# Splitting the pairwise level matmuls of the HGRN recurrence into half-height column tiles on TensorE

A Trainium2 kernel in raw Bass, reviewed for correctness before it was run.

## The reference

~~~python
import jax, jax.numpy as jnp
from jax import lax
import numpy as np
D_MODEL = 2048
BATCH = 1
SEQ = 256
DEPTH = 2
N_MIXERS = 2
HGRN_EXPAND = 128
HGRN_HEADS = D_MODEL // HGRN_EXPAND
HGRN_F_DIM = HGRN_HEADS * HGRN_EXPAND
HGRN_I_DIM = D_MODEL
HGRN_HEAD_I = HGRN_I_DIM // HGRN_HEADS
CHUNK = 64
CONV_WIDTH = 3
D_FF = 5632
EPS = 1e-6
N_HGRN = (DEPTH + 1) // 2
N_SC = DEPTH // 2
kernel_name = "hgrn2_shortconv_interleaved_trunk"
def rms_norm(x, w):
    x32 = x.astype(jnp.float32)
    y = x32 * lax.rsqrt(jnp.mean(x32 * x32, axis=-1, keepdims=True) + EPS)
    return (y * w.astype(jnp.float32)).astype(x.dtype)
def causal_dwconv(u, w):
    K = w.shape[0]
    T = u.shape[1]
    up = jnp.pad(u, ((0, 0), (K - 1, 0), (0, 0)))
    return sum(up[:, k:k + T] * w[k] for k in range(K))
def chunked_gated_recurrence(q, k, v, logf):
    B, T, H, dk = q.shape
    dv = v.shape[-1]
    n = T // CHUNK
    def to_chunks(a):
        return a.reshape(B, n, CHUNK, H, a.shape[-1]).transpose(1, 0, 3, 2, 4)
    causal = jnp.tril(jnp.ones((CHUNK, CHUNK), dtype=bool))
    def step(S, inp):
        qc, kc, vc, gc = inp
        b = jnp.cumsum(gc, axis=2)
        rel = b[:, :, :, None, :] - b[:, :, None, :, :]
        rel = jnp.where(causal[:, :, None], rel, -jnp.inf)
        A = jnp.einsum('bhtd,bhsd,bhtsd->bhts', qc, kc, jnp.exp(rel))
        o = jnp.einsum('bhts,bhsv->bhtv', A, vc) + jnp.einsum('bhtd,bhdv->bhtv', qc * jnp.exp(b), S)
        b_last = b[:, :, -1:, :]
        S = jnp.exp(b_last[:, :, 0, :])[..., None] * S + jnp.einsum(
            'bhsd,bhsv->bhdv', kc * jnp.exp(b_last - b), vc)
        return S, o
    S0 = jnp.zeros((B, H, dk, dv), jnp.float32)
    _, o = lax.scan(step, S0, (to_chunks(q), to_chunks(k), to_chunks(v), to_chunks(logf)))
    return o.transpose(1, 0, 3, 2, 4).reshape(B, T, H * dv)
def hgrn2_mixer(xn, w_in, lb, out_gain, w_out):
    B, T, _ = xn.shape
    proj = xn @ w_in
    q, fr, v, g = jnp.split(proj, [HGRN_F_DIM, 2 * HGRN_F_DIM, 2 * HGRN_F_DIM + HGRN_I_DIM], axis=-1)
    q = jax.nn.silu(q.astype(jnp.float32)) * (HGRN_EXPAND ** -0.5)
    f = lb + (1.0 - lb) * jax.nn.sigmoid(fr.astype(jnp.float32))
    k = 1.0 - f
    logf = jnp.log(f)
    def heads(a, d):
        return a.reshape(B, T, HGRN_HEADS, d).astype(jnp.float32)
    o = chunked_gated_recurrence(heads(q, HGRN_EXPAND), heads(k, HGRN_EXPAND),
                                 heads(v, HGRN_HEAD_I), heads(logf, HGRN_EXPAND))
    o = rms_norm(o, out_gain) * jax.nn.silu(g.astype(jnp.float32))
    return (o @ w_out.astype(jnp.float32)).astype(xn.dtype)
def short_conv_mixer(xn, w_in, conv_w, w_out):
    proj = xn @ w_in
    gb, gc, h = jnp.split(proj, 3, axis=-1)
    y = gb * causal_dwconv(gc * h, conv_w)
    return y @ w_out
def conv_glu_ffn(xn, w_up, conv_w, w_down):
    u = causal_dwconv(xn @ w_up, conv_w)
    gate, val = jnp.split(u, 2, axis=-1)
    return (jax.nn.silu(gate) * val) @ w_down
def setup_inputs(seed: int = 0) -> dict:
    key = jax.random.key(seed)
    ks = jax.random.split(key, 16)
    f32 = jnp.float32
    def w(k, shape, fan_in):
        return jax.random.normal(k, shape, f32) * (fan_in ** -0.5)
    def gain(k, shape):
        return 1.0 + 0.02 * jax.random.normal(k, shape, f32)
    return {
        "x": jax.random.normal(ks[0], (BATCH, SEQ, D_MODEL), f32),
        "norm_mix": gain(ks[1], (DEPTH, D_MODEL)),
        "norm_ffn": gain(ks[2], (DEPTH, D_MODEL)),
        "hgrn_w_in": w(ks[3], (N_HGRN, D_MODEL, 2 * HGRN_F_DIM + 2 * HGRN_I_DIM), D_MODEL),
        "hgrn_lb_table": 0.1 * jax.random.normal(ks[4], (DEPTH + 1, HGRN_F_DIM), f32),
        "hgrn_out_norm": gain(ks[5], (N_HGRN, HGRN_I_DIM)),
        "hgrn_w_out": w(ks[6], (N_HGRN, HGRN_I_DIM, D_MODEL), HGRN_I_DIM),
        "sc_w_in": w(ks[7], (N_SC, D_MODEL, 3 * D_MODEL), D_MODEL),
        "sc_conv": w(ks[8], (N_SC, CONV_WIDTH, D_MODEL), CONV_WIDTH),
        "sc_w_out": w(ks[9], (N_SC, D_MODEL, D_MODEL), D_MODEL),
        "ffn_w_up": w(ks[10], (DEPTH, D_MODEL, 2 * D_FF), D_MODEL),
        "ffn_conv": w(ks[11], (DEPTH, CONV_WIDTH, 2 * D_FF), CONV_WIDTH),
        "ffn_w_down": w(ks[12], (DEPTH, D_FF, D_MODEL), D_FF),
        "final_norm": gain(ks[13], (D_MODEL,)),
    }
def reference(x, norm_mix, norm_ffn, hgrn_w_in, hgrn_lb_table, hgrn_out_norm, hgrn_w_out,
              sc_w_in, sc_conv, sc_w_out, ffn_w_up, ffn_conv, ffn_w_down, final_norm):
    lb_all = jnp.cumsum(jax.nn.softmax(hgrn_lb_table.astype(jnp.float32), axis=0), axis=0)
    h = x
    for i in range(DEPTH):
        j = i // N_MIXERS
        xn = rms_norm(h, norm_mix[i])
        if i % N_MIXERS == 0:
            mix = hgrn2_mixer(xn, hgrn_w_in[j], lb_all[i], hgrn_out_norm[j], hgrn_w_out[j])
        else:
            mix = short_conv_mixer(xn, sc_w_in[j], sc_conv[j], sc_w_out[j])
        h = h + mix.astype(h.dtype)
        h = h + conv_glu_ffn(rms_norm(h, norm_ffn[i]), ffn_w_up[i], ffn_conv[i], ffn_w_down[i]).astype(h.dtype)
    return rms_norm(h, final_norm)
_drawn_inputs = setup_inputs
def setup_inputs(seed=0):
    import zlib
    import numpy as np
    out = dict(_drawn_inputs(seed))
    spreads = {}
    factors = {'hgrn_lb_table': 7.612, 'hgrn_out_norm': 3.49, 'final_norm': 7.726, 'norm_ffn': 5.137}
    for name, (base, spread) in spreads.items():
        noise = np.random.default_rng([zlib.crc32(name.encode()), seed]).standard_normal(out[name].shape)
        drawn = base * np.exp(spread * noise) if base else spread * noise
        out[name] = __import__('jax').numpy.asarray(drawn.astype(out[name].dtype))
    for name, factor in factors.items():
        out[name] = (out[name] * factor).astype(out[name].dtype)
    return out
~~~

## The kernel before

This version passed the check below.

Parts that the change does not touch are left out, as marked.

~~~python
from contextlib import ExitStack
import concourse.bass as bass
from concourse import mybir
F32 = mybir.dt.float32
F32R = mybir.dt.float32r
U8 = mybir.dt.uint8
ALU = mybir.AluOpType
ACT = mybir.ActivationFunctionType
P = 128
D = 2048
T = 256
FF = 5632
TAPS = 3
EPS = 1e-6
DT = D // P
FT = FF // P
HEADS = 16
TG = 4
GC = TG * P
KC = 2
KW = 4
TW = 2
GW = TW * P
RING = 4
STAGES = 2
SETS = 2
RUN = 2
LEVELS = [1, 2, 4, 8, 16, 32, 64, 128]
HALF = P // 2
MASKS = (2 + len(LEVELS) - 1) * P
NORM_MIX, NORM_FFN, LB, OUT_NORM = 0, 2 * DT, 4 * DT, 7 * DT
SC_CONV = 8 * DT
FFN_CONV = SC_CONV + TAPS * DT
FFN_ROWS = 2 * TAPS * 2 * FT
PARS = FFN_CONV + FFN_ROWS
class Phase:
    def __init__(self, before, n, groups, k_tiles, scales=0, corrects=True, parts=2, wide_group=None):
        self.n, self.groups, self.cpg, self.parts = n, groups, k_tiles // KC, parts
        self.cpi, self.api = groups * self.cpg, groups * parts
# ... lines 40 to 47 left out
    def wide(self, g):
        return self.parts == 1 or g == self.wide_group
    def steps(self, first, g):
        if self.wide(g):
            order = [(0, k) for k in range(self.cpg)]
# ... lines 53 to 64 left out
V_GROUP = 2
PAIR_SPLIT, OWN_PRODUCT, OWN_HIGH, OWN_LOW = 1, 9, 10, 12
HGRN_IN = Phase(None, 4, 4, DT, scales=3, wide_group=V_GROUP)
HGRN_OUT = Phase(HGRN_IN, 2, 2, DT)
UP0 = Phase(HGRN_OUT, 11, 2, DT, scales=2)
DOWN0 = Phase(UP0, 2, 2, FT, corrects=False, parts=1)
SC_IN = Phase(DOWN0, 2, 6, DT, scales=6)
SC_OUT = Phase(SC_IN, 2, 2, DT, corrects=False)
UP1 = Phase(SC_OUT, 11, 2, DT, scales=2)
DOWN1 = Phase(UP1, 2, 2, FT, corrects=False, parts=1)
CHUNKS = DOWN1.c0 + DOWN1.n * DOWN1.cpi
X_LOADED_BEFORE = {1: 1, 3: 2, 4: 3}
LATE_PARAMETERS_BEFORE = 7
X_BEFORE_SPLIT = {0: 0, 1: 1, 3: 2}
X_LATE_AT, X_LATE = 0, 3
BOUND_AT = 1
SQUARES_AT = [1, 3, 4, 5]
SQUARES_BY = [4, 8, 16, 24, 32]
S_RS_HGRN = 0
WARM = 16
S_HGRN = S_RS_HGRN + 1
LEVEL, OUTPUT = range(2)
PLAN = [(3, LEVEL, 0), (5, LEVEL, 1), (6, LEVEL, 2), (8, LEVEL, 3), (10, LEVEL, 4),
        (12, LEVEL, 5), (13, LEVEL, 6), (14, LEVEL, -1), (15, LEVEL, 7), (17, OUTPUT, 0)]
LEAD = 2
HGRN_STAGES = len(PLAN)
RS_AT = 6
LATE_RS_AT = 8
S_RS_OUT = S_HGRN + HGRN_STAGES * HGRN_IN.n
S_RS_UP0 = S_RS_OUT + 1
S_DOWN = S_RS_UP0 + 1
S_RS_SC = S_DOWN + DT // TG
S_RS_UP1, S_H = S_RS_SC + 1, S_RS_SC + 2
QUARTER = P // 4
TURN_H_AT = [3, 6, 17, 24]
MOVE_H_AT = [12, 20, 28, 36]
def loop(e, phase, body, peel_last=False):
    body(0, True)
    end = phase.n - peel_last
    if end > 2:
# ... lines 105 to 110 left out
def trunk(nc, x, parameters, hgrn_w_in, hgrn_w_out, sc_w_in, sc_w_out, ffn_w_up, ffn_w_down, final_norm, identity,
          level_masks, out):
    with ExitStack() as ctx:
        def sb(name, shape, dt=F32):
            return ctx.enter_context(nc.sbuf_tensor(name, shape, dt))
        def sem(name):
            return ctx.enter_context(nc.semaphore(name))
        with nc.sbuf_tensor("act", [P, FT, 2, T], F32R) as act:
# ... lines 119 to 121 left out
        def scratch(name, shape, dt=F32):
            return scratch_at.enter_context(nc.sbuf_tensor(name, shape, dt))
# ... lines 124 to 126 left out
        kh = scratch("kh", [P, TG, T])
        ql = scratch("ql", [P, 2, TG, P])
        kl = scratch("kl", [P, 2, TG, P])
        vt = scratch("vt", [P, TG, 2, P])
        a_diag = scratch("a_diag", [P, TG, 2, P])
# ... lines 132 to 162 left out
        acc = ctx.enter_context(nc.psum_tensor("acc", [P, SETS, TW, 2 * T], F32))
        side = ctx.enter_context(nc.psum_tensor("side", [P, STAGES, TG * T], F32))
# ... lines 165 to 222 left out
        def by_feature(t):
            return t.rearrange("p (a j f) -> p j a f", a=4, f=QUARTER)
        def features(t):
            return t.rearrange("p (j a f) -> p j a f", a=4, f=QUARTER)
        y_tok = h[:].rearrange("p j t -> p (j t)").rearrange("p (b n) -> p b n", b=T // P)
        block = ctx.enter_context(nc.Block())
# ... lines 229 to 241 left out
        def _(sp):
            def move_h(m, a, q):
                src = turned_to[m % 2][a * QUARTER:(a + 1) * QUARTER].rearrange("p (b q n) -> p b q n", q=4, n=P)
                first = m * GC + a * P
                sp.dma_start(h_tok[q * QUARTER:(q + 1) * QUARTER, :, first:first + P], src[:, :, q, :]) \
                    .then_inc(h_moved[m % 2], 16)
            def stream(phase, w, column):
                def body(i, first):
                    for g in range(phase.groups):
                        for kk, (part, k, _, _) in enumerate(phase.steps(first, g)):
                            c = phase.c0 + g * phase.cpg + kk
                            if first and phase is HGRN_IN and g == 0 and kk in X_LOADED_BEFORE:
# ... lines 254 to 281 left out
            sp.dma_start(h[:, 0:TW, :], x[:, 0:TW, :]).then_inc(first_x_loaded, 16)
            stream(HGRN_IN, hgrn_w_in[0], lambda i, g: i * GC + [D, 0, 2 * D, 3 * D][g])
            stream(HGRN_OUT, hgrn_w_out[0], lambda i, g: i * (2 * GC) + g * GC)
            stream(UP0, ffn_w_up[0], lambda i, g: i * GC + g * FF)
            stream(DOWN0, ffn_w_down[0], lambda i, g: i * (2 * GC) + g * GC)
            stream(SC_IN, sc_w_in[0], lambda i, g: i * (2 * GC) + (g // 3) * GC + [D, 2 * D, 0][g % 3])
            stream(SC_OUT, sc_w_out[0], lambda i, g: i * (2 * GC) + g * GC)
            stream(UP1, ffn_w_up[1], lambda i, g: i * GC + g * FF)
            stream(DOWN1, ffn_w_down[1], lambda i, g: i * (2 * GC) + g * GC)
            y = out[0].rearrange("(b p) n -> p b n", p=P)
            for b in range(T // P):
# ... lines 293 to 304 left out
        def _(act_e):
# ... lines 306 to 323 left out
            def phase_of(phase, pieces, peel_last=False, ahead=None):
                def body(i, first):
                    for g in range(phase.groups):
                        for kk, (part, _, _, ends) in enumerate(phase.steps(first, g)):
                            if ahead:
                                ahead(i, g, kk)
# ... lines 330 to 358 left out
            def residual_phase(phase, r0, weight, rs_n=None, carry=None):
                def pieces(i, first, g, kk):
                    if carry and first:
                        carry(g, kk)
                    if rs_n is not None and first and (g, kk) == (0, RS_AT):
                        root(rs_n)
                    part, _, _, ends = phase.steps(first, g)[kk]
                    tile = i * (2 * TG) + g * TG
                    if rs_n is not None and kk == phase.cpg - 1:
# ... lines 368 to 426 left out
            def gates_and_products(i, g, kk):
# ... lines 428 to 431 left out
                if n == PAIR_SPLIT:
                    act_e.wait_ge(product_ready, at(i, 2, 1))
                    nc.scalar.activation(pair_parts[:, 0], kl[:, 0].rearrange("p j t -> p (j t)"), ACT.Copy) \
                        .then_inc(product_hi_ready, 1)
                if n == OWN_HIGH:
# ... lines 437 to 439 left out
            phase_of(HGRN_IN, hgrn, ahead=gates_and_products)
            residual_phase(HGRN_OUT, 0, NORM_FFN, rs_n=1, carry=lambda g, kk: output_steps(HGRN_IN.n - 1, g, kk))
            up_phase(UP0, 0, 2)
            def turned_residual(n):
# ... lines 444 to 482 left out
            def finish(b):
# ... lines 484 to 490 left out
                for n in range(2):
                    act_e.wait_ge(y_scaled, 2 * b + n + 1)
                    act_e.dma_start(out[0].rearrange("(b p) n -> p b n", p=P)[:, b, n * GC:(n + 1) * GC],
                                    y_tok[:, b, n * GC:(n + 1) * GC]).then_inc(y_stored, 16)
            phase_of(DOWN1, final, peel_last=True)
        @block.vector
        def _(dve):
# ... lines 498 to 508 left out
            def phase_of(phase, pieces, peel_last=False, ahead=None, into=None):
                def body(i, first):
                    links[2] = 0
                    for g in range(phase.groups):
                        for kk, (part, _, _, ends) in enumerate(phase.steps(first, g)):
                            c = phase.c0 + g * phase.cpg + kk
                            last = isinstance(i, int) and i * phase.cpi + c + RING >= CHUNKS
# ... lines 516 to 599 left out
            def residual_phase(phase, r0, sq0, weight, rs_n=None, rs_stage=None, ahead=None):
                carry = carried.pop() if carried else None
                def pieces(i, first, g, kk):
                    if carry and first:
                        carry(g, kk)
                    if rs_n is not None and first and (g, kk) == (0, RS_AT):
                        rms(rs_n, rs_stage)
                    part, _, _, ends = phase.steps(first, g)[kk]
                    tile = i * (2 * TG) + g * TG
                    r, sq = (n0 + g * phase.parts for n0 in (r0, sq0))
# ... lines 610 to 618 left out
                    elif rs_n is None and ends:
# ... lines 620 to 627 left out
                        normed(i, phase, r, sq, part, tile, weight)
                phase_of(phase, pieces, ahead=ahead, into=lambda g: tb)
            def up_phase(phase, n, rs_n, rs_stage, conv):
                late_links = 7
# ... lines 632 to 655 left out
                def pieces(i, first, g, kk):
# ... lines 657 to 662 left out
                    if (g, kk) == (1, 0):
                        await_scaled(i, phase, 0)
                        convolve(lambda ins: link(ins, i), ta, conv + i * TG, 2 * FT, (0, 1))
                    if (g, kk) == (1, 1):
                        convolve(lambda ins: link(ins, i), ta, conv + i * TG, 2 * FT, (2, 3)).then_inc(conv_ready, 1)
                phase_of(phase, pieces, into=lambda g: pad[:, :, TAPS - 1:])
                late[0] += late_links * phase.n
                carried.append(lambda g, kk: late_steps(phase.n - 1, g, kk))
            def lower_bound():
                table = par[:, LB:LB + 3 * HEADS].rearrange("p (r h) -> p r h", r=3)
# ... lines 673 to 704 left out
            def level_operands(i, m):
                n = LEVELS[m]
                await_mark(i)
                pre, su = halves(fpre[:], n), halves(suf[:], n)
                buf = m % 2
                q_to = ql[:, buf].rearrange("p j (w n) -> p (j w) n", n=n)
                if n == 1:
                    link(v.tensor_tensor(q_to, halves(qh[:], n)[:, :, 1], pre[:, :, 1], ALU.mult), i)
                    v.tensor_tensor(kl[:, buf].rearrange("p j (w n) -> p (j w) n", n=n), q_to, halves(kh[:], n)[:, :, 0],
                                    ALU.mult).then_inc(product_ready, 1)
                    v.memset(su[:, :, 1], 1.0)
# ... lines 716 to 718 left out
                if n == P:
                    v.tensor_tensor(kl[:, buf], kh[:, :, 0:P], suf[:, :, 0:P], ALU.mult).then_inc(qk_ready, 1)
                    return
                k_to = kl[:, buf].rearrange("p j (w z n) -> p j w z n", z=2, n=n)
                for b in range(T // P):
                    o = v.tensor_tensor(k_to[:, :, :, b], keys(kh, b, n), keys(suf, b, n), ALU.mult)
                o.then_inc(qk_ready, 1)
                dve.wait_ge(qk_ready, at(i, len(LEVELS), m + 1))
                shape = [P, TG * T // (2 * n), n]
                mark(v.tensor_tensor(su[:, :, 0], su[:, :, 0], pre[:, :, 1, n - 1:n].to_broadcast(shape), ALU.mult))
# ... lines 729 to 732 left out
            def prefixes(i, m):
                n = LEVELS[m]
                pre = halves(fpre[:], n)
                shape = [P, TG * T // (2 * n), n]
                await_mark(i)
                mark(v.tensor_tensor(pre[:, :, 1], pre[:, :, 1], pre[:, :, 0, n - 1:n].to_broadcast(shape), ALU.mult))
            def take_stage(i, stage):
# ... lines 740 to 742 left out
                if m < 0:
                    mask = masks[:, None, 0:T].to_broadcast([P, TG, T])
                    o = v.copy_predicated(a_diag[:].rearrange("p j b t -> p j (b t)"), mask,
                                          src.rearrange("p (j t) -> p j t", j=TG))
                elif LEVELS[m] < P:
                    n = LEVELS[m]
                    at_mask = T + m * P
                    mask = masks[:, at_mask:at_mask + P].rearrange("p (w n) -> p w n", n=n)
# ... lines 751 to 830 left out
            def levels(i, first, g, kk):
# ... lines 832 to 835 left out
                if n == 0:
                    dve.wait_ge(gate_sig, at(i, 3, 2))
                    v.scalar_tensor_tensor(out=qh[:], in0=ta[:], scalar=float(P) ** -0.5, in1=tb[:],
                                           op0=ALU.mult, op1=ALU.mult).then_inc(qk_ready, 1)
                    dve.wait_ge(qk_ready, at(i, len(LEVELS), 1))
                    level_operands(i, 0)
                if n == PAIR_SPLIT:
                    product_low_parts(i, 0, kl[:, 0], pair_parts)
                if n == OWN_LOW:
                    product_low_parts(i, 1, tb[:], own_parts)
# ... lines 846 to 849 left out
                for after, what, m in PLAN:
                    if what == LEVEL and 0 <= m < len(LEVELS) - 1 and n == (after - LEAD + 1 if m else 1):
                        prefixes(i, m)
                for after, what, m in PLAN:
                    if what == LEVEL and m > 0 and n == after - LEAD:
                        level_operands(i, m)
                for stage in done:
                    take_stage(i, stage)
            phase_of(HGRN_IN, hgrn, ahead=levels, into=lambda g: ta)
            late[0] += 4 * HGRN_IN.n
            carried.append(lambda g, kk: output_sums(HGRN_IN.n - 1, g, kk))
            def last_output(i, first, g, kk):
                if first:
# ... lines 863 to 884 left out
            def sc(i, first, g, kk):
# ... lines 886 to 890 left out
                if g % 3 == 2 and kk == 0:
                    link(convolve(lambda ins: link(ins, i), tb, SC_CONV + tile, DT), i)
                if kk != last:
                    return
# ... lines 895 to 901 left out
                else:
# ... lines 903 to 905 left out
                    split_act(i, tile, tb[:])
            phase_of(SC_IN, sc, into=lambda g: pad[:, :, TAPS - 1:] if g % 3 == 1 else ta)
            residual_phase(SC_OUT, 16, 24, NORM_FFN + DT)
            up_phase(UP1, UP0.n, 4, S_RS_UP1, FFN_CONV + TAPS * 2 * FT)
            carry = carried.pop()
            def final(i, first, g, kk):
# ... lines 912 to 915 left out
                if first and g * DOWN1.cpg + kk in TURN_H_AT:
# ... lines 917 to 921 left out
                    v.transpose(turned_to[m % 2],
                                h[:, m * TG:(m + 1) * TG, :].rearrange("p j (b n) -> p b j n", n=QUARTER)).then_inc(h_turned, 1)
                if (n, kk) == (DT // TG - 1, RING):
                    dve.wait_ge(sq_tok_ready, n * (T // P))
# ... lines 926 to 947 left out
                                    ALU.mult) \
                        .then_inc(y_ready, 1)
            def add_down(g, b, cols):
                v.tensor_tensor(by_feature(h_tok[:, b, cols]), by_feature(h_tok[:, b, cols]), features(acc[:, g % SETS, b, :]),
                                ALU.add) \
                    .then_inc(sum_ready, 1)
            def finish(n, g, b, cols):
                if b == 0:
                    dve.wait_ge(first_block_done, 1)
                else:
                    dve.wait_ge(hi_used, CHUNKS + RING)
                v.tensor_tensor(features(y_tok[:, b, cols]), by_feature(h_tok[:, b, cols]),
                                features(acc[:, g % SETS, b, :]), ALU.add).then_inc(sum_ready, 1)
                dve.wait_ge(sq_tok_ready, n * (T // P) + b + 1)
                v.scalar_tensor_tensor(out=std[:, b:b + 1], in0=sq_tok[:, n, b:b + 1], scalar=1.0 / D,
                                       in1=sq_part[:, b:b + 1], op0=ALU.mult, op1=ALU.add).then_inc(var_ready, 1)
                dve.wait_ge(std_ready, 6 + b)
                v.reciprocal(rs[:, b:b + 1], std[:, b:b + 1]).then_inc(y_scale, 1)
                dve.wait_ge(y_scale, b + 1)
                dve.wait_ge(y_ready, n * (T // P))
                y = y_tok[:, b, 2 * GC:3 * GC]
                v.tensor_scalar(y, y, rs[:, b:b + 1], None, ALU.mult).then_inc(y_tok_ready, 1)
                v.scalar_tensor_tensor(out=y_tok[:, b, cols], in0=y_tok[:, b, cols], scalar=rs[:, b:b + 1],
                                       in1=final_w[:, cols], op0=ALU.mult, op1=ALU.mult).then_inc(y_last_ready, 1)
            phase_of(DOWN1, final, True)
        @block.tensor
        def _(pe):
            mm = nc.tensor.matmul
            def stage(s, steps, i=0, per=0):
                pe.wait_ge(stage_free, at(i, per, s + 1))
                for step in steps:
                    o = step(side[:, s % STAGES])
                o.then_inc(stage_done, 1)
            def turn(src, column, n=P):
                return lambda to: nc.tensor.transpose(to[:, column:column + n], src, ident[0:n, 0:n])
            def token_sums(column):
                blocks = (sq_acc[:, :, 0:P], sq_mirror[:])
                return [lambda to, b=b, j=j: mm(to[:, column + b:column + b + 1], blocks[b][:, j],
                                                ones[:, 0:1], start=(j == 0), stop=(j == 1))
                        for b in range(T // P) for j in range(2)]
            def sum_squares(n, s, tokens_too=False):
                pe.wait_ge(sq_sum, SQUARES_BY[n])
                stage(s, [lambda to, j=j: mm(to[:, 0:T], ones[:], sq_acc[:, j, :], start=(j == 0), stop=(j == 1))
                          for j in range(2)] + (token_sums(T) if tokens_too else []))
            def feature_highs(to, c, src, k, begin, second_half=None):
                w = w_parts[:, c % RING]
                for q in range(KW):
                    if second_half and q == KW // 2:
                        second_half()
                    for j in range(TW):
                        o = mm(to[:, j, :], w[:, q, 0, j * P:(j + 1) * P],
                               src[:, k * KW + q, :, :].rearrange("p n t -> p (n t)"), start=begin and q == 0,
                               stop=False, skip_group_check=True)
                o.then_inc(hi_used, 1)
            def feature_lows(to, c, src, k, end):
                w = w_parts[:, c % RING]
                for q in range(KW):
                    for j in range(TW):
                        o = mm(to[:, j, T:], w[:, q, 1, j * P:(j + 1) * P], src[:, k * KW + q, 0, :], start=False,
                               stop=end and q == KW - 1, skip_group_check=True)
                o.then_inc(lo_used, 1)
            def x_block(src, t, n, b):
                return x_mirror[:, t, n] if b else src[:, t, n, 0:P]
            def value_highs(c, b, src, k, begin):
                w = w_parts[:, c % RING]
                for q in range(KC):
                    for n in range(2):
                        o = mm(acc[:, b, 0, :], x_block(src, k * KC + q, n, b), w[:, 2 * q:2 * q + 2, 0, :],
                               start=begin and q == 0 and n == 0, stop=False)
                return o
            def value_lows(c, b, src, k, end):
                w = w_parts[:, c % RING]
                for q in range(KC):
                    o = mm(acc[:, b, 0, :], x_block(src, k * KC + q, 0, b), w[:, 2 * q:2 * q + 2, 1, :],
                           start=False, stop=end and q == KC - 1)
                return o
            def value_run(i, first, src, chunks, between):
                for b in range(T // P):
                    for c, k, begin, end in chunks:
                        if begin:
                            pe.wait_ge(acc_free, at(i, HGRN_IN.api, V_GROUP * HGRN_IN.parts + b + 1))
                        if b == 0:
                            pe.wait_ge(hi_ready, at(i, HGRN_IN.cpi, c + 1))
                        elif first:
                            pe.wait_ge(mirror_ready, k * KC // TG + 1)
                        high = value_highs(c, b, src, k, begin)
                        if b:
                            high.then_inc(hi_used, 1)
                            value_lows(c, b, src, k, end).then_inc(lo_used, 1)
                            between(c)
                    if b == 0:
                        for c, k, begin, end in chunks:
                            pe.wait_ge(lo_ready, at(i, HGRN_IN.cpi, c + 1 + RING))
                            low = value_lows(c, b, src, k, end)
                            if end:
                                low.then_inc(first_values_done, 1)
            def wide_tokens(to, c, src, k, begin, end, blocks=range(T // P)):
                w = w_parts[:, c % RING]
                for q in range(KC):
                    t = k * KC + q
                    hi, lo = (w[:, 2 * q:2 * q + 2, n, :] for n in range(2))
                    for b in blocks:
                        x_hi, x_lo = (src[:, t, n, b * P:(b + 1) * P] for n in range(2))
                        bank = to[:, b, :]
                        mm(bank, x_hi, hi, start=begin and q == 0, stop=False)
                        low = mm(bank, x_hi, lo, start=False, stop=False)
                        high = mm(bank, x_lo, hi, start=False, stop=end and q == KC - 1)
                return low, high
            def last_chunks(to, c0, src, steps):
                for b in range(T // P):
                    for n, (_, k, begin, end) in enumerate(steps):
                        if b == 0:
                            pe.wait_ge(hi_ready, c0 + n + 1)
                            pe.wait_ge(lo_ready, c0 + n + 1 + RING)
                        low, high = wide_tokens(to, c0 + n, src, k, begin, end, [b])
                        if b:
                            low.then_inc(lo_used, 1)
                            high.then_inc(hi_used, 1)
                        elif end:
                            high.then_inc(first_block_done, 1)
            def await_second_half():
                pe.wait_ge(xn_ready, 2)
                pe.wait_ge(hi_ready, 1)
            def phase_of(phase, src, ready, ready0, per=1, rs=None, pieces=None, carry=None, rs_at=(0, RS_AT)):
                def between(i, first, g, kk):
                    if carry and first:
                        carry(g, kk)
                    if first and rs and (g, kk) == rs_at:
                        sum_squares(*rs)
                    if pieces:
                        pieces(i, first, g, kk)
                def body(i, first):
                    for g in range(phase.groups):
                        seen = 0
                        steps = phase.steps(first, g)
                        ends_here = phase is DOWN1 and i == DOWN1.n - 1 and g == DOWN1.groups - 1
                        for run in phase.runs(first, g, phase.cpg - RING * ends_here):
                            if g == phase.wide_group:
                                c0 = phase.c0 + g * phase.cpg
                                value_run(i, first, src, [(c0 + kk, *steps[kk][1:]) for kk in run],
                                          lambda c: between(i, first, g, c - c0))
                                continue
                            chunks = []
                            for kk in run:
                                part, k, begin, end = steps[kk]
                                c = phase.c0 + g * phase.cpg + kk
                                a = g * phase.parts + part
                                if begin:
                                    pe.wait_ge(acc_free, at(i, phase.api, phase.a0 + a + 1))
                                need = k + 1 if phase.parts == 2 else k * KC // TG + 1
                                halves = first and c == 0
                                if halves:
                                    pe.wait_ge(xn_ready, 1)
                                    pe.wait_ge(first_rows_ready, 1)
                                    seen = need
                                elif first and g == 0 and need > seen:
                                    pe.wait_ge(ready, ready0 + need * per)
                                    seen = need
                                if not halves:
                                    pe.wait_ge(hi_ready, at(i, phase.cpi, c + 1))
                                to = acc[:, a % SETS]
                                if phase.parts == 1:
                                    pe.wait_ge(lo_ready, at(i, phase.cpi, c + 1 + RING))
                                    low, high = wide_tokens(to, c, src, k, begin, end)
                                    low.then_inc(lo_used, 1)
                                    high.then_inc(hi_used, 1)
                                else:
                                    feature_highs(to, c, src, k, begin, await_second_half if halves else None)
                                chunks.append((c, to, k, end))
                            if phase.parts == 1:
                                between(i, first, g, run[0])
                                continue
                            for kk in run[:-1]:
                                between(i, first, g, kk)
                            for c, to, k, end in chunks:
                                pe.wait_ge(lo_ready, at(i, phase.cpi, c + 1 + RING))
                                feature_lows(to, c, src, k, end)
                            between(i, first, g, run[-1])
                        if ends_here:
                            last_chunks(acc[:, g % SETS], CHUNKS - RING, src, steps[-RING:])
                loop(pe, phase, body)
            pe.sem_inc(hi_used, RING)
            pe.sem_inc(lo_used, RING)
            pe.wait_ge(inits, 1)
            for _ in range(WARM):
                mm(side[:, 0, 0:P], ones[:], ones[:], start=True, stop=True)
            def output(i, g, kk):
                if (g, kk) != (0, 1):
                    return
                pe.wait_ge(acc_free, at(i, HGRN_IN.api, (V_GROUP + 1) * HGRN_IN.parts + SETS))
                pe.wait_ge(stage_free, at(i, HGRN_STAGES, S_HGRN + HGRN_STAGES - 1 + STAGES))
                steps = []
                for j in range(TG):
                    for b, a, col, begin, end in ((0, a_diag[:, j, 0], 0, j % 2 == 0, True),
                                                  (0, a_off[:, j], P, False, False),
                                                  (1, a_diag[:, j, 1], P, False, True)):
                        steps.append(lambda to, j=j, b=b, a=a, col=col, begin=begin, end=end: mm(
                            to[:, j * T + col:j * T + col + P], vt[:, j, b], a, start=begin, stop=end,
                            skip_group_check=True))
                stage(S_HGRN + HGRN_STAGES - 1, steps, i, HGRN_STAGES)
            def hgrn(i, first, g, kk):
                if not first:
                    output(i - 1, g, kk)
                n = g * HGRN_IN.cpg + kk - 2 * HGRN_IN.cpg
                for s, (after, what, m) in enumerate(PLAN):
                    if n != after or what == OUTPUT:
                        continue
                    if what == LEVEL:
                        if m < 1:
                            parts, halves = (own_parts, 2) if m < 0 else (pair_parts, 1)
                            pe.wait_ge(product_parts_ready, at(i, 2, 1 - m))
                            steps = [lambda to, c=c, n=n: mm(to[:, c * GC:(c + 1) * GC], sum_ones[:],
                                                             parts[:, n, c * GC:(c + 1) * GC], start=(n == 0),
                                                             stop=(n == 1))
                                     for c in range(halves) for n in range(2)]
                        else:
                            pe.wait_ge(qk_ready, at(i, len(LEVELS), m + 1))
                            steps = [lambda to, j=j: mm(to[:, j * P:(j + 1) * P], kl[:, m % 2, j], ql[:, m % 2, j],
                                                        start=True, stop=True) for j in range(TG)]
                    stage(S_HGRN + s, steps, i, HGRN_STAGES)
            G = DT // TG
            phase_of(HGRN_IN, xn, xn_ready, 0, 2, (0, S_RS_HGRN, True), hgrn, rs_at=divmod(LATE_RS_AT, HGRN_IN.cpg))
            phase_of(HGRN_OUT, act, act_ready, 0, 1, (1, S_RS_OUT), carry=lambda g, kk: output(HGRN_IN.n - 1, g, kk))
            phase_of(UP0, xn, xn_ready, 2 * G, 2, (2, S_RS_UP0))
            def turn_sums(n):
                pe.wait_ge(acc_free, DOWN0.a0 + n + 1 + SETS)
                pe.wait_ge(ident_loaded, 16)
                stage(S_DOWN + n, [turn(sums[:, b, j * P:(j + 1) * P], j * T + b * P)
                                   for j in range(TG) for b in range(T // P)])
            def turn_down(i, first, g, kk):
                n = i * DOWN0.groups + g
                if kk == 0 and n:
                    turn_sums(n - 1)
            def turn_last(g, kk):
                if (g, kk) == (0, 0):
                    turn_sums(DT // TG - 1)
            phase_of(DOWN0, act, act_ready, G, pieces=turn_down)
            phase_of(SC_IN, xn, xn_ready, 4 * G, 2, (3, S_RS_SC), carry=turn_last)
            phase_of(SC_OUT, act, act_ready, G + UP0.n)
            phase_of(UP1, xn, xn_ready, 6 * G, 2, (4, S_RS_UP1))
            phase_of(DOWN1, act, act_ready, 2 * G + UP0.n)
_WEIGHTS = ["hgrn_w_in", "hgrn_w_out", "sc_w_in", "sc_w_out", "ffn_w_up", "ffn_w_down", "final_norm"]
_PARAMETERS = ["norm_mix", "norm_ffn", "hgrn_lb_table", "hgrn_out_norm", "sc_conv", "ffn_conv"]
def kernel(**inputs):
    import numpy as np
    import concourse.bacc as bacc
    from concourse.bass_utils import run_bass_kernel_spmd
    nc = bacc.Bacc("TRN2", target_bir_lowering=False, num_devices=1)
    x = np.asarray(inputs["x"]).reshape(T, DT, P)
    rows = [np.asarray(inputs[name]).reshape(-1, P) for name in _PARAMETERS]
    arrays = {"in_x": np.ascontiguousarray(x.transpose(2, 1, 0)),
              "in_parameters": np.ascontiguousarray(np.concatenate(rows, axis=0).T)}
    arrays.update({f"in_{name}": np.ascontiguousarray(inputs[name]) for name in _WEIGHTS})
    s, t = np.arange(P)[:, None], np.arange(P)[None, :]
    pairs = [((s // (2 * n) == t // (2 * n)) & (s // n % 2 == 0))[:, np.arange(P) // n % 2 == 1] for n in LEVELS[:-1]]
    arrays["in_identity"] = np.eye(P, dtype=np.float32)
    arrays["in_level_masks"] = np.concatenate([m[::turn] for m in [s == t] + pairs for turn in (1, -1)],
                                              axis=1).astype(np.uint8)
    args = [nc.dram_tensor(k, a.shape, mybir.dt.from_np(a.dtype), kind="ExternalInput").ap() for k, a in arrays.items()]
    args.append(nc.dram_tensor("out", (1, T, D), F32, kind="ExternalOutput").ap())
    trunk(nc, *args)
    return run_bass_kernel_spmd(nc, [arrays], core_ids=[0]).results[0]["out"]
~~~

## The change

For levels 2 to 64, each key row meets only queries in its own token block, so a full 128 by 128 product per head computes many pairs that the level mask then drops. The change issues two matmuls per head, each with 64 keys as the stationary operand and the 64 query columns that can pair with them. They write to PSUM partitions 0–63 and 64–127, so they use different column tiles of the array. Level 128 keeps the full product.

~~~diff
--- before.py
+++ after.py
@@ -1144,8 +1144,21 @@
                         steps.append(lambda to, j=j, b=b, a=a, col=col, begin=begin, end=end: mm(
                             to[:, j * T + col:j * T + col + P], vt[:, j, b], a, start=begin, stop=end,
                             skip_group_check=True))
                 stage(S_HGRN + HGRN_STAGES - 1, steps, i, HGRN_STAGES)
+            def near(t, m, r):
+                if LEVELS[m] == HALF:
+                    return t[:, r * HALF:(r + 1) * HALF]
+                if r:
+                    return t[:, QUARTER:3 * QUARTER]
+                return t.rearrange("p (a n) -> p a n", n=QUARTER)[:, ::3]
+            def level_steps(m):
+                if LEVELS[m] == P:
+                    return [lambda to, j=j: mm(to[:, j * P:(j + 1) * P], kl[:, m % 2, j], ql[:, m % 2, j], start=True,
+                                               stop=True) for j in range(TG)]
+                return [lambda to, j=j, r=r: mm(near(to[r * HALF:(r + 1) * HALF, j * P:(j + 1) * P], m, r),
+                                                kl[:, m % 2, j, r * HALF:(r + 1) * HALF], near(ql[:, m % 2, j], m, r),
+                                                start=True, stop=True) for j in range(TG) for r in range(2)]
             def hgrn(i, first, g, kk):
                 if not first:
                     output(i - 1, g, kk)
                 n = g * HGRN_IN.cpg + kk - 2 * HGRN_IN.cpg
@@ -1161,10 +1174,9 @@
                                                              stop=(n == 1))
                                      for c in range(halves) for n in range(2)]
                         else:
                             pe.wait_ge(qk_ready, at(i, len(LEVELS), m + 1))
-                            steps = [lambda to, j=j: mm(to[:, j * P:(j + 1) * P], kl[:, m % 2, j], ql[:, m % 2, j],
-                                                        start=True, stop=True) for j in range(TG)]
+                            steps = level_steps(m)
                     stage(S_HGRN + s, steps, i, HGRN_STAGES)
             G = DT // TG
             phase_of(HGRN_IN, xn, xn_ready, 0, 2, (0, S_RS_HGRN, True), hgrn, rs_at=divmod(LATE_RS_AT, HGRN_IN.cpg))
             phase_of(HGRN_OUT, act, act_ready, 0, 1, (1, S_RS_OUT), carry=lambda g, kk: output(HGRN_IN.n - 1, g, kk))
~~~

## The check

The check is the build for the chip, then a run in the instruction-level simulator with its race detector on. The run must end, and the outputs must be finite and agree with the reference within bounds. The ways it can end:

A. it passes
B. a data race: two accesses to the same memory (SBUF, PSUM or DRAM) that nothing orders, a PSUM bank conflict among them
C. a semaphore race: a wait that different increments can meet, or an increment or clear that is not ordered with a wait and can change what the wait sees
D. deadlock or hang: instructions wait on each other for ever, whether the build finds the cycle, the simulator stops, or the run times out
E. NaN or inf turns up in an output or on the way
F. wrong values: finite, but they differ from the reference by more than the check allows
G. a read of memory that was never written or still holds another tile's data, or an access out of bounds
H. the build refuses the kernel: no space, an operand or instruction that the hardware rules do not allow, or a check of the builder such as low-precision accumulation
I. the chip stops the program with an error

## The review, before the run

**Index geometry.** This is the first place such a change could go wrong.
- Rows of `kl` are laid out as `(w z n)`. `z=0` holds block 0 keys and `z=1` holds block 1 keys. The mask construction `m[::turn]` with `turn` in `(1, -1)` shows that block 1 rows are mirrored.
- `ql` has 64 compact queries per block in token order.
- For n ≤ 32, rows 0–63 hold block 0 tokens 0–63 and block 1 tokens 127–64. Their queries are columns 0–31 and 96–127, which is `[:, ::3]` over four groups of 32.
- Rows 64–127 need columns 32–95, which is `t[:, QUARTER:3 * QUARTER]`.
- For n = 64, block 0 keys are rows 0–63 with columns 0–63. Block 1 keys are rows 64–127 with columns 64–127. The `HALF` branch matches.
- Every position where the mask is one is therefore computed, so wrong values are unlikely.

**Shapes and legality.**
- `lhsT` is [128, 64], the moving operand is 64 columns and the output is 64 by 64. Both strided views are [., 2, 32].
- Output partitions start at 0 or 64, which are legal column-tile positions.
- `ql` and `kl` are allocated with the default F32, not F32R.
- Each write stays within one 2 KiB bank.

**PSUM groups.** Every matmul has `start=True, stop=True`, so no partial sum is open when another start clears the bits. The page "PSUM — Partial Sum Buffer" of the Trainium skill says that a start clears bits and not data. It also says that different quadrants are independent.

**Ordering.**
- `pe.wait_ge(qk_ready, ...)` still precedes the reads of `ql` and `kl`.
- `stage` still waits on `stage_free` and increments `stage_done` once, on the last matmul.
- Matmuls finish in program order, so that one increment also covers the r = 0 tile.
- Increment counts per trip are unchanged. No race or deadlock is visible.

**Coverage of `side`.** This is the place that deserves the least trust. The old steps wrote all 128 rows and columns 0–511 of the stage buffer. The new steps write only half of that area. For n ≤ 32 and r = 0, rows 0–63 of columns 32–95 in each head are left alone. For n ≤ 32 and r = 1, rows 64–127 of columns 0–31 and 96–127 are left alone.

The consumer `take_stage` is unchanged. It builds a [128, 128] mask with `masks[:, at_mask:at_mask + P]` and appears to take the whole product under `copy_predicated`. It therefore also reads the masked-off quarters.

Trip 0 shows what those quarters hold:
- Stage 0 (`S_RS_HGRN`) uses `side[:, 0]`. It writes columns 0–255, plus token sums in columns 256 and 257.
- The `WARM` matmuls write `side[:, 0, 0:P]`.
- Stage 1 is level m = 0. It uses `side[:, 1]` and fills columns 0–511 on all rows, so later partial writes there leave finite stale data.
- Stage 2 is level m = 1 with n = 2. It uses `side[:, 0]`.
- For heads j = 2 and 3 (columns 256–511), no earlier shown instruction wrote rows 0–63 of columns 288–351 or 416–479. The same holds for rows 64–127 of columns 258–287, 352–383, 384–415 and 480–511.
- The first full write of `side[:, 0]` is the m = -1 stage, stage 8, which comes too late.

The diff adds no memset, and `WARM` is not widened. The mask keeps the stale values out of `a_diag`, so on the chip the result would be right. In the simulator those bytes are NaN and were never written, and VectorE still reads them. If operands are checked when they are read, the run stops there. If only instruction results are checked, the predicated copy hides the NaN and the run passes. An unseen initial memset of `side` would also save it, but the old version had no need of one.

**Numerics.** The fp32 products that are kept are the same as before.

Chances: A 0.34, B 0.02, C 0.01, D 0.01, E 0.12, F 0.03, G 0.40, H 0.06, I 0.01.

Forecast: G

## The result

The version read memory that it had not written, or went out of bounds.

~~~text
RuntimeError: Attempt to read data for psum tensor side (id: 2) accessed memory that's partially uninitialized
~~~

## The repair

A later version passed the same check. Against the failing version:

~~~diff
--- before.py
+++ after.py
@@ -1123,20 +1123,21 @@
                                 pe.wait_ge(lo_ready, at(i, phase.cpi, c + 1 + RING))
                                 feature_lows(to, c, src, k, end)
                             between(i, first, g, run[-1])
                         if ends_here:
                             last_chunks(acc[:, g % SETS], CHUNKS - RING, src, steps[-RING:])
                 loop(pe, phase, body)
             pe.sem_inc(hi_used, RING)
             pe.sem_inc(lo_used, RING)
             pe.wait_ge(inits, 1)
-            for _ in range(WARM):
-                mm(side[:, 0, 0:P], ones[:], ones[:], start=True, stop=True)
+            for n in range(WARM):
+                column = n % TG * P
+                mm(side[:, n // TG % STAGES, column:column + P], ones[:], ones[:], start=True, stop=True)
             def output(i, g, kk):
                 if (g, kk) != (0, 1):
                     return
                 pe.wait_ge(acc_free, at(i, HGRN_IN.api, (V_GROUP + 1) * HGRN_IN.parts + SETS))
                 pe.wait_ge(stage_free, at(i, HGRN_STAGES, S_HGRN + HGRN_STAGES - 1 + STAGES))
                 steps = []
                 for j in range(TG):
                     for b, a, col, begin, end in ((0, a_diag[:, j, 0], 0, j % 2 == 0, True),
                                                   (0, a_off[:, j], P, False, False),
~~~

## Why

The fault is in `level_steps`. The old steps wrote `to[:, j * P:(j + 1) * P]`, which is all 128 rows of columns 0–511 of the stage buffer. For levels 2 to 64 the new steps write two 64 by 64 tiles per head, half of that area. The consumer on VectorE, `take_stage`, was not changed. Its mask is still `masks[:, at_mask:at_mask + P]`, over all 128 rows and all 128 columns of each head. It therefore still takes the whole product, including quarters that no matmul of that stage wrote.

The read of those quarters passes only if an earlier instruction wrote them. In trip 0 the writers of `side` in PE order are as follows.
- The warm-up writes `side[:, 0, 0:P]`, which is columns 0–127 of buffer 0, sixteen times.
- Stage 0 (`S_RS_HGRN`) uses buffer 0. It writes `to[:, 0:T]`, columns 0–255, and the token sums in columns 256 and 257.
- Stage 1 is level m = 0 in buffer 1. Its sums write columns 0–511 on every row.
- Stage 2 is level m = 1, with n = 2, in buffer 0. It is the first partial write.

At stage 2, heads 0 and 1 lie in columns 0–255, which stage 0 already filled. Heads 2 and 3 lie in columns 256–511, where only columns 256 and 257 have older data. For head 2, the r = 0 tile writes rows 0–63 of columns 256–287 and 352–383. The r = 1 tile writes rows 64–127 of columns 288–351. This leaves unwritten:
- rows 0–63 of columns 288–351;
- rows 64–127 of columns 258–287 and 352–383.

Head 3 has the same gaps 128 columns on, and rows 64–127 of columns 384 and 385 as well, since no token sums lie there. The first full write of buffer 0 is the m = -1 stage, which is stage 8. A read of stage 2 therefore finds some bytes written and some not, which is what "partially uninitialized" on `side` says.

The repair changes only the warm-up. With `column = n % TG * P` and buffer `n // TG % STAGES`, n = 0–3 fill columns 0–511 of buffer 0 and n = 4–7 fill those of buffer 1. Then n = 8–15 repeat both. All of this precedes stage 0 on PE. No level read of these columns can meet unwritten memory after that.

The part that matters is columns 256–511 of buffer 0. The writes to buffer 1 are not needed by this count, because stage 1 fills columns 0–511 of it before the first partial write there. The number and size of the matmuls do not change.

The repair does not compute the skipped quarters. It gives them finite contents, and the mask must still drop them. The read is now properly defined, so the check is met rather than evaded. The result still rests on the mask, as it did before. The later version passed, which fits.

The message names neither the instruction nor the stage. That it was stage 2 of trip 0 follows from the count. The operation that `take_stage` uses for levels below P is not printed.

## On a chip

Probably no harm: the mask arrays are zero at every skipped position, and if the level branch uses the predicated copy that the m < 0 branch shows, stale values never reach `a_diag`. Within one process PSUM on the chip keeps whatever an earlier kernel left there (the Trainium skill, "PSUM — Partial Sum Buffer"), so a consumer that multiplied by the mask could be spoilt by a leftover NaN or infinity. This rests on the code for the mask, on the skill page for the leftovers, and on an assumption for the unprinted level operation.

## The review in hindsight

The review was right, in letter and in cause. The deciding step was to compare what the stage buffer receives with what the unchanged consumer takes: "The new steps write only half of that area." It then listed the earlier writers of `side[:, 0]`, found only columns 0–257 covered, and named the gaps in heads 2 and 3. It also noted "`WARM` is not widened", which is where the repair went.

One flaw is the hedge "If only instruction results are checked, the predicated copy hides the NaN and the run passes", which, together with the chance of an unseen memset, left A at 0.34. The review had already said that those bytes were never written and that VectorE reads them. The check in fact refuses such a read, whatever the mask does with the value afterwards.

## What to carry to other kernels

When a change makes a producer write less than before, compare the new written area with what every unchanged reader still takes, partition half by partition half and column by column. For the parts left out, list the earlier writers of that same buffer from the start of the program; one buffer of a rotating pair may be covered and the other not. A mask that drops the values does not excuse the read: the simulator refused it. Here, writing the area once beforehand let the check pass, but the mask must still drop what was written.
